# A change to a kernel

A Trainium2 kernel in Tile. Each change is traced through the code before it is run; then its result is given, and at the end why.

## The inputs

From the reference program:

~~~python
D_MODEL = 1024
BATCH = 1
SEQ = 512
DEPTH = 2
DEC_BATCH = 8
DEC_SEQ = 16
PAST_LEN = 128
CHUNK = 64
N_MIXERS = 2
N_A = (DEPTH + 1) // 2
N_B = DEPTH // 2
EPS = 1e-5
EXPAND = 2
D_INNER = EXPAND * D_MODEL
SSM_HEAD_DIM = 64
SSM_HEADS = D_INNER // SSM_HEAD_DIM
SSM_STATE = 128
SSM_GROUPS = 8
HEADS_PER_GROUP = SSM_HEADS // SSM_GROUPS
GN = SSM_GROUPS * SSM_STATE
CONV_WIDTH = 4
CONV_DIM = D_INNER + 2 * GN
SSD_CHUNK = CHUNK
A_PROJ = D_INNER + CONV_DIM + SSM_HEADS
NORM_GROUP = D_INNER // SSM_GROUPS
G_WIDTH = EXPAND * D_MODEL
G_CHUNK = 128
G_GROUPS = 8
G_GROUP_DIM = G_WIDTH // G_GROUPS
B_PROJ = 3 * G_WIDTH
kernel_name = 'hybrid_ssd_gmlp_streaming_step'
_drawn_inputs = setup_inputs
def setup_inputs(seed: int = 0) -> dict:
    key = jax.random.key(seed)
    ks = jax.random.split(key, 20)
    f32 = jnp.float32
    def nrm(k, shape, scale):
        return scale * jax.random.normal(k, shape, f32)
    x_prompt = nrm(ks[0], (BATCH, SEQ, D_MODEL), 1.0)
    x_sample = nrm(ks[1], (DEC_BATCH, DEC_SEQ, D_MODEL), 1.0)
    cache_conv = nrm(ks[2], (N_A, DEC_BATCH, CONV_WIDTH - 1, CONV_DIM), 1.0)
    state_ssm = nrm(ks[3], (N_A, DEC_BATCH, SSM_HEADS, SSM_HEAD_DIM, SSM_STATE), 0.1)
    norm_w = 1.0 + nrm(ks[4], (DEPTH, D_MODEL), 0.1)
    final_norm_w = 1.0 + nrm(ks[5], (D_MODEL,), 0.1)
    a_w_in = nrm(ks[6], (N_A, D_MODEL, A_PROJ), D_MODEL ** -0.5)
    a_conv_w = nrm(ks[7], (N_A, CONV_WIDTH, CONV_DIM), CONV_WIDTH ** -0.5)
    a_conv_b = nrm(ks[8], (N_A, CONV_DIM), 0.02)
    dt0 = jnp.exp(jax.random.uniform(ks[9], (N_A, SSM_HEADS), f32, math.log(1e-3), math.log(1e-1)))
    a_dt_bias = dt0 + jnp.log(-jnp.expm1(-dt0))
    a_log = jnp.log(jax.random.uniform(ks[10], (N_A, SSM_HEADS), f32, 1.0, 16.0))
    a_d = 1.0 + nrm(ks[11], (N_A, SSM_HEADS), 0.1)
    a_norm_w = 1.0 + nrm(ks[12], (N_A, D_INNER), 0.1)
    a_w_out = nrm(ks[13], (N_A, D_INNER, D_MODEL), D_INNER ** -0.5)
    b_w_in = nrm(ks[14], (N_B, D_MODEL, B_PROJ), D_MODEL ** -0.5)
    b_ln_w = 1.0 + nrm(ks[15], (N_B, G_WIDTH), 0.1)
    b_ln_b = nrm(ks[16], (N_B, G_WIDTH), 0.02)
    b_w_sp = nrm(ks[17], (N_B, G_GROUPS, G_CHUNK, G_CHUNK), G_CHUNK ** -0.5)
    b_b_sp = 1.0 + nrm(ks[18], (N_B, G_GROUPS, G_CHUNK), 0.1)
    b_w_out = nrm(ks[19], (N_B, G_WIDTH, D_MODEL), G_WIDTH ** -0.5)
    return {'x_prompt': x_prompt, 'x_sample': x_sample,
            'cache_conv': cache_conv, 'state_ssm': state_ssm,
            'norm_w': norm_w, 'final_norm_w': final_norm_w,
            'a_w_in': a_w_in, 'a_conv_w': a_conv_w, 'a_conv_b': a_conv_b,
            'a_dt_bias': a_dt_bias, 'a_log': a_log, 'a_d': a_d,
            'a_norm_w': a_norm_w, 'a_w_out': a_w_out,
            'b_w_in': b_w_in, 'b_ln_w': b_ln_w, 'b_ln_b': b_ln_b,
            'b_w_sp': b_w_sp, 'b_b_sp': b_b_sp, 'b_w_out': b_w_out}
def setup_inputs(seed=0):
    import zlib
    import numpy as np
    out = dict(_drawn_inputs(seed))
    spreads = {}
    factors = {'b_ln_b': 2.911}
    for name, (base, spread) in spreads.items():
        noise = np.random.default_rng([zlib.crc32(name.encode()), seed]).standard_normal(out[name].shape)
        drawn = base * np.exp(spread * noise) if base else spread * noise
        out[name] = __import__('jax').numpy.asarray(drawn.astype(out[name].dtype))
    for name, factor in factors.items():
        out[name] = (out[name] * factor).astype(out[name].dtype)
    return out
~~~

## The kernel

This version passes the check below.

~~~python
from collections import deque
from contextlib import ExitStack
import concourse.bass as bass
import concourse.tile as tile
from concourse import mybir
from concourse._compat import with_exitstack
F32 = mybir.dt.float32
F32R = mybir.dt.float32r
I32 = mybir.dt.int32
AF = mybir.ActivationFunctionType
ALU = mybir.AluOpType
PSUM = bass.MemoryType.PSUM
P = 128
D = 1024
NT = 640
TT = 5
KD = D // P
HEADS = 32
GROUPS = 8
EPS = 1e-5
STEP = (-2 ** (-13 / 27), 2 ** (-4 / 9), -2 ** (-1 / 3))
SEED = 0x5EF9B8AF - 2 ** 31
HALVES = ((0, 384), (384, 640))
_C = {}
_off = 0
for _n, _w in (("nw0", 8), ("ident", 128), ("dtb", 32), ("alog", 32), ("sel", 32), ("blk", 8),
               ("triP", 128), ("triS", 128), ("sufP", 128), ("sufS", 128),
               ("convw", 128), ("convb", 32), ("dskip", 16), ("anw", 16), ("lnw", 16), ("lnb", 16)):
    _C[_n] = (_off, _off + _w)
    _off += _w
NCST = _off
NCST1 = _C["triP"][0]
@with_exitstack
def hybrid_step(ctx: ExitStack, tc: tile.TileContext, xin, xT0, cst, wdt, cache, wA, wAo, h0in, wB, wBv, wBo,
                lnwb, spc, bsp, nwb, y_out, nconv_out, sspP_out, sspS_out, v_out):
    nc = tc.nc
    V, S, G, T = nc.vector, nc.scalar, nc.gpsimd, nc.tensor
    const = ctx.enter_context(tc.tile_pool(name="const", bufs=1))
    wpool = ctx.enter_context(tc.tile_pool(name="wpool", bufs=3))
    npool = ctx.enter_context(tc.tile_pool(name="npool", bufs=1))
    small = ctx.enter_context(tc.tile_pool(name="small", bufs=4))
    ps_in = ctx.enter_context(tc.tile_pool(name="ps_in", bufs=2, space=PSUM))
    ps_m = ctx.enter_context(tc.tile_pool(name="ps_m", bufs=2, space=PSUM))
    ps_y = ctx.enter_context(tc.tile_pool(name="ps_y", bufs=2, space=PSUM))
    ps_op = ctx.enter_context(tc.tile_pool(name="ps_op", bufs=2, space=PSUM))
    h1 = const.tile([P, TT, D], F32, name="h1")
    csb = const.tile([P, NCST], F32, name="csb")
    ones = const.tile([P, P], F32, name="ones")
    V.memset(ones, 1.0)
    S.activation(small.tile([P, 1], F32, name="pre"), ones[:, 0:1], AF.Exp)
    def C(n):
        a, b = _C[n]
        return csb[:, a:b]
    ident, triP, triS = C("ident"), C("triP"), C("triS")
    def mm(out, lhsT, rhs, start=True, stop=True):
        T.matmul(out, lhsT=lhsT, rhs=rhs, start=start, stop=stop)
    def rsqrt(src, eps, n, src2=None):
        x = small.tile([P, n], F32, name="rx", tag="rx")
        r = small.tile([P, n], F32, name="rr", tag="rr")
        t = small.tile([P, n], F32, name="rt", tag="rt")
        if src2 is None:
            V.tensor_scalar(x, src, eps, None, ALU.add)
        else:
            V.scalar_tensor_tensor(x, src, eps, src2, ALU.add, ALU.add)
        V.tensor_scalar(r.bitcast(I32), x.bitcast(I32), 1, None, ALU.logical_shift_right)
        V.tensor_scalar(r.bitcast(I32), r.bitcast(I32), -1.0, float(0x5F3759DF if n > 1 else SEED), ALU.mult, ALU.add)
        for k in range(3):
            if n > 1:
                V.tensor_tensor(out=t, in0=r, in1=r, op=ALU.mult)
                V.scalar_tensor_tensor(t, t, -0.5, x, ALU.mult, ALU.mult)
                V.scalar_tensor_tensor(r, t, 1.5, r, ALU.add, ALU.mult)
            else:
                V.scalar_tensor_tensor(t, r, r, x, ALU.mult, ALU.mult)
                V.scalar_tensor_tensor(r, t, -3 * STEP[k] ** 2, r, ALU.add, ALU.mult)
        return r
    def wsplit(eng, pool, src, scale=None):
        raw = (pool or wpool).tile([P, 1024], F32, name="raw", tag="raw", bufs=2)
        nc.sync.dma_start(out=raw, in_=src)
        H = wpool.tile([P, 1024], F32R, name="wh", tag="wh", bufs=4)
        L = wpool.tile([P, 1024], F32R, name="wl", tag="wl", bufs=4)
        if scale is None:
            S.copy(out=H, in_=raw)
            eng.tensor_tensor(out=L, in0=raw, in1=H.bitcast(F32), op=ALU.subtract)
        else:
            S.activation(H, raw, AF.Identity, scale=scale)
            V.scalar_tensor_tensor(L, raw, scale, H.bitcast(F32), ALU.mult, ALU.subtract)
        return H, L
    class Stream:
        def __init__(self, srcs, ahead):
            self.srcs, self.ahead, self.got, self.n, self.pools = srcs, ahead, [], 0, {}
        def fill(self, ahead):
            while len(self.got) < min(len(self.srcs), self.n + ahead):
                i = len(self.got)
                self.got.append(wsplit(G if i in on_pool else V, self.pools.get(i), *self.srcs[i]))
        def first(self, n, between):
            raw = wpool.tile([P, 1024], F32, name="raw", tag="raw", bufs=2)
            H = wpool.tile([P, 1024], F32R, name="wh", tag="wh", bufs=4)
            L = wpool.tile([P, 1024], F32R, name="wl", tag="wl", bufs=4)
            for i in range(n):
                sl = slice(i * 1024 // n, (i + 1) * 1024 // n)
                nc.sync.dma_start(out=raw[:, sl], in_=self.srcs[0][0][:, sl])
                between(i)
                S.copy(out=H[:, sl], in_=raw[:, sl])
                V.tensor_tensor(out=L[:, sl], in0=raw[:, sl], in1=H[:, sl].bitcast(F32), op=ALU.subtract)
            self.got.append(None)
            self.n = 1
            return H, L
        def next(self, ahead=None):
            self.fill(1 + (self.ahead if ahead is None else ahead))
            r = self.got[self.n]
            self.got[self.n] = None
            self.n += 1
            return r
    def norm_tiles():
        xH = npool.tile([P, KD, NT], F32R, name="xH", tag="xH")
        xL = npool.tile([P, KD, NT], F32R, name="xL", tag="xL")
        return xH, xL
    def norm_first(zp, rb):
        xH, xL = norm_tiles()
        xt = zp.tile([P, KD, NT], F32, name="xt")
        nc.sync.dma_start(out=csb[:, :8], in_=cst[:, :8])
        nc.sync.dma_start(out=xt[:, 0, :], in_=xT0[0])
        dw = zp.tile([P, KD, HEADS], F32, name="dw")
        nc.sync.dma_start(out=dw, in_=wdt)
        dHL = zp.tile([P, KD, 2, HEADS], F32R, name="dHL")
        S.copy(out=dHL[:, :, 0], in_=dw)
        V.tensor_tensor(out=dHL[:, :, 1], in0=dw, in1=dHL[:, :, 0].bitcast(F32), op=ALU.subtract)
        W = stream.first(2, lambda i: [nc.sync.dma_start(out=xt[:, k, :], in_=xT0[k]) for k in ((1,), range(2, KD))[i]])
        nc.sync.dma_start(out=csb[:, 8:NCST1], in_=cst[:, 8:NCST1])
        acc = [zp.tile([P, NT], F32, name=f"sqa{i}") for i in range(2)]
        for k in range(KD):
            w = C("nw0")[:, k:k + 1]
            S.activation(xH[:, k, :], xt[:, k, :], AF.Identity, scale=w)
            V.scalar_tensor_tensor(xL[:, k, :], xt[:, k, :], w, xH[:, k, :].bitcast(F32), ALU.mult, ALU.subtract)
        stream.fill(1)
        warm = ps_op.tile([P, 512], F32, name="warm", tag="op")
        for _ in range(13):
            mm(warm[:, :P], ones, ones)
        pdt, px0 = [[pool.tile([P, 512], F32, name="pin", tag=tag)[:, :b - a] for a, b in HALVES]
                    for pool, tag in ((ps_y, "y"), (ps_in, "in"))]
        def dt_step(k):
            lw = dHL[:, k].rearrange("p a h -> p (a h)")
            for (a, b), o in zip(HALVES, pdt):
                mm(o[:64], lw, xH[:, k, a:b], start=(k == 0), stop=False)
                mm(o[:64], lw, xL[:, k, a:b], start=False, stop=(k == KD - 1))
        dt_step(0)
        for k in range(KD):
            if k + 1 < KD:
                dt_step(k + 1)
            for h in range(2):
                in_proj_step(W, (xH, xL), px0[h], h, k)
        dtT = zp.tile([64, NT], F32, name="dtT")
        for (a, b), o in zip(HALVES, pdt):
            S.copy(out=dtT[:, a:b], in_=o[:64])
        for k in range(KD):
            if k < 2:
                S.activation(acc[k], xt[:, k, :], AF.Square, scale=1.0 / 32)
            else:
                S.activation(xt[:, k, :], xt[:, k, :], AF.Square, scale=1.0 / 32)
                (V if k % 2 else G).tensor_tensor(out=acc[k % 2], in0=acc[k % 2], in1=xt[:, k, :], op=ALU.add)
        V.tensor_tensor(out=acc[0], in0=acc[0], in1=acc[1], op=ALU.add)
        rs = small.tile([P, TT], F32, name="rs0")
        def fin():
            pms = ps_m.tile([P, TT], F32, name="pms", tag="m")
            for t in range(TT):
                mm(pms[:, t:t + 1], acc[0][:, t * P:(t + 1) * P], ones[:, 0:1])
            V.tensor_copy(rs, rsqrt(pms, EPS, TT))
            ptd = ps_m.tile([P, TT, HEADS], F32, name="ptd", tag="m")
            for t in range(TT):
                mm(ptd[:, t, :], dtT[:, t * P:(t + 1) * P], C("sel")[:64])
            return ptd
        def half(a, b):
            pb = ps_m.tile([P, 512], F32, name="pb", tag="m")
            for t in range(a // P, b // P):
                dg = zp.tile([P, P], F32, name="dg", tag="dg", bufs=2)
                V.tensor_scalar(dg, ident, rs[:, t:t + 1], None, ALU.mult)
                mm(pb[:, t * P - a:(t + 1) * P - a], ones, dg)
            S.copy(out=rb[:, a:b], in_=pb[:, :b - a])
        return (xH, xL), px0, rs, fin, half
    def norm_tile(t, zp, nwt):
        ss = small.tile([P, 1], F32, name="ss")
        xs = zp.tile([P, D], F32, name=f"xs{t}")
        S.activation(xs, h1[:, t, :], AF.Square, scale=1.0 / 32, accum_out=ss)
        rs = rsqrt(ss, EPS, 1)
        V.scalar_tensor_tensor(xs, h1[:, t, :], rs, nwt, ALU.mult, ALU.mult)
        return xs
    def norm_transpose(xHL, t, xs):
        xH, xL = xHL
        tsl = slice(t * P, (t + 1) * P)
        for kk in range(2):
            pt = ps_y.tile([P, 4, P], F32, name="pt", tag="y")
            for k in range(4):
                T.transpose(out=pt[:, k, :], in_=xs[:, (4 * kk + k) * P:(4 * kk + k + 1) * P], identity=ident)
            hv = xH[:, 4 * kk:4 * kk + 4, tsl]
            S.copy(out=hv, in_=pt)
            V.tensor_tensor(out=xL[:, 4 * kk:4 * kk + 4, tsl], in0=pt, in1=hv.bitcast(F32), op=ALU.subtract)
    def in_proj_step(W, xT, o, h, k):
        (wH, wL), (xH, xL) = W, xT
        a, b = HALVES[h]
        ks = slice(k * P, (k + 1) * P)
        mm(o, wH[:, ks], xH[:, k, a:b], start=(k == 0), stop=False)
        mm(o, wH[:, ks], xL[:, k, a:b], start=False, stop=False)
        mm(o, wL[:, ks], xH[:, k, a:b], start=False, stop=(k == KD - 1))
    def token_sums(sq):
        ps = ps_m.tile([P, NT // 4], F32, name="pss", tag="m")
        sv = sq.rearrange("p (t j c) -> p j t c", j=4, c=32)
        for j in range(4):
            mm(ps[32 * j:32 * j + 32].rearrange("p (t c) -> p t c", c=32), ones[:, 0:32], sv[:, j])
        tr = small.tile([P, NT // 4], F32, name="tr", tag="tr", bufs=1)
        V.transpose(out=tr, in_=ps)
        return tr.rearrange("p (t c) -> p t c", c=32)[:, :, 0]
    side = deque()
    def pump(n=1):
        for _ in range(min(n, len(side))):
            side.popleft()()
    def in_proj(W, xT, pool=None, tag="in", at=(1, 3, 5, 7, 9, 11, 13)):
        outs = []
        for h, (a, b) in enumerate(HALVES):
            o = (pool or ps_in).tile([P, 512], F32, name="pin", tag=tag)[:, :b - a]
            outs.append(o)
            for k in range(KD):
                in_proj_step(W, xT, o, h, k)
                if 8 * h + k in at:
                    pump()
        return outs
    def out_proj(Ws, ys, acc, pieces=range(2 * TT), banks="oyoyoyoyoy", after=None, at=(1, 3)):
        for p in pieces:
            t, dh = p // 2, p % 2
            tsl = slice(t * P, (t + 1) * P)
            dsl = slice(dh * 512, (dh + 1) * 512)
            ps = bank(banks[p], "pop")
            n = len(ys)
            for i in range(n):
                (wH, wL), (yH, yL) = Ws[i], ys[i]
                mm(ps, yH[:, tsl], wH[:, dsl], start=(i == 0), stop=False)
                mm(ps, yL[:, tsl], wH[:, dsl], start=False, stop=False)
                mm(ps, yH[:, tsl], wL[:, dsl], start=False, stop=(i == n - 1))
            acc(ps, t, dsl)
            if after is not None:
                after(t, dsl, dh)
            if p in at:
                pump()
    def bank(b, n):
        return {"o": ps_op, "y": ps_y, "m": ps_m}[b].tile([P, 512], F32, name=n, tag={"o": "op"}.get(b, b))
    def split(dst_pool, src, tag, bufs=1):
        y = dst_pool.tile([P, 2, NT], F32R, name="yHL", tag=tag, bufs=bufs)
        S.copy(out=y[:, 0], in_=src)
        V.tensor_tensor(out=y[:, 1], in0=src, in1=y[:, 0].bitcast(F32), op=ALU.subtract)
        return y[:, 0], y[:, 1]
    def wo(g):
        return [(wAo[f], C("anw")[:, f:f + 1]) for f in (2 * g, 2 * g + 1)]
    units, names = [], []
    for g in range(GROUPS):
        part = [("x0", wA[16 + 2 * g]), ("x1", wA[17 + 2 * g])] if g != 1 else []
        part += [("B", wA[32 + g]), ("C", wA[40 + g]), ("z0", wA[2 * g])]
        if 0 < g < GROUPS - 1:
            part += [("o",) + w for w in wo(g - 1)]
        part.append(("z1", wA[2 * g + 1]))
        if g == 0:
            part += [("x0", wA[18]), ("x1", wA[19])]
        names += [p[0] for p in part]
        units += [p[1:] for p in part]
    units += wo(GROUPS - 2) + wo(GROUPS - 1)
    units += [(wBv[i],) for i in range(16)]
    for g in range(GROUPS):
        units += [(wB[f],) for f in (2 * g, 16 + 2 * g)]
        if 0 < g < GROUPS - 1:
            units += [(wBo[f],) for f in (2 * g - 2, 2 * g - 1)]
        units += [(wB[f],) for f in (2 * g + 1, 17 + 2 * g)]
    units += [(wBo[f],) for f in (12, 13, 14, 15)]
    on_pool = {3, 4, 5, 6} | {i for i, n in enumerate(names) if n in ("C","z0")}
    stream = Stream(units, 2)
    with ExitStack() as ca:
        ap = ca.enter_context(tc.tile_pool(name="ap", bufs=1))
        w1 = ca.enter_context(tc.tile_pool(name="w1", bufs=2))
        cp = ExitStack()
        pp = cp.enter_context(tc.tile_pool(name="pp", bufs=1))
        rb = ap.tile([P, NT], F32, name="rb")
        xT, px0, rs, norm_fin, norm_half = norm_first(pp, rb)
        ptds = []
        side.append(lambda: ptds.append(norm_fin()))
        side += [lambda h=h: norm_half(*h) for h in HALVES]
        px1 = in_proj(stream.next(), xT, ps_op, "op", at=(2, 10, 12))
        ptd = ptds[0]
        nc.sync.dma_start(out=csb[:, NCST1:], in_=cst[:, NCST1:])
        cw = ap.tile([P, 160], F32, name="cw")
        V.tensor_scalar(cw, csb[:, _C["convw"][0]:_C["convb"][1]], 0.5, None, ALU.mult)
        nea = ap.tile([P, HEADS], F32, name="nea")
        S.activation(nea, C("alog"), AF.Exp)
        xr = pp.tile([P, TT, HEADS], F32, name="xr")
        for t in range(TT):
            V.scalar_tensor_tensor(xr[:, t], ptd[:, t], rs[:, t:t + 1], C("dtb"), ALU.mult, ALU.add)
        u = pp.tile([P, TT, HEADS], F32, name="u")
        V.scalar_tensor_tensor(u, xr, -1.0, xr, ALU.mult, ALU.min)
        S.activation(u, u, AF.Exp)
        z = pp.tile([P, TT, HEADS], F32, name="z")
        V.tensor_scalar(z, u, 2.0, None, ALU.add)
        V.reciprocal(out=z, in_=z)
        V.tensor_tensor(out=z, in0=u, in1=z, op=ALU.mult)
        z2 = pp.tile([P, TT, HEADS], F32, name="z2")
        V.tensor_tensor(out=z2, in0=z, in1=z, op=ALU.mult)
        V.tensor_scalar(u, z2, 1.0 / 17, None, ALU.mult)
        for d in (15, 13, 11, 9, 7, 5, 3):
            V.scalar_tensor_tensor(u, u, 1.0 / d, z2, ALU.add, ALU.mult)
        V.tensor_scalar(z, z, 2.0, None, ALU.mult)
        V.scalar_tensor_tensor(u, u, 1.0, z, ALU.add, ALU.mult)
        dt = ap.tile([P, TT, HEADS], F32, name="dt")
        V.scalar_tensor_tensor(dt, xr, 0.0, u, ALU.max, ALU.add)
        dtA = pp.tile([P, TT, HEADS], F32, name="dtA")
        V.scalar_tensor_tensor(dtA, dt, -1.0, nea.rearrange("p (o h) -> p o h", o=1).broadcast_to([P, TT, HEADS]),
                               ALU.mult, ALU.mult)
        la = ap.tile([P, TT, HEADS], F32, name="la")
        esu = ap.tile([P, TT, HEADS], F32, name="esu")
        elt = ap.tile([P, HEADS], F32, name="elt")
        etot = ap.tile([P, 12, HEADS], F32, name="etot")
        V.tensor_copy(etot[:, 0:4, :], dtA[:, 0:4, :])
        V.tensor_tensor(out=etot[:, 4:12, :], in0=dtA[:, 4:5, :].broadcast_to([P, 8, HEADS]),
                        in1=C("blk").rearrange("p (b o) -> p b o", o=1).broadcast_to([P, 8, HEADS]), op=ALU.mult)
        dram = ca.enter_context(tc.tile_pool(name="dram", bufs=1, space=bass.MemoryType.DRAM))
        laT = pp.tile([HEADS, 2, NT], F32, name="laT")
        laD = dram.tile([HEADS, 2, NT], F32, name="laD")
        def cum_sums():
            pla = ps_m.tile([P, 2, TT, HEADS], F32, name="pla", tag="m")
            for t in range(TT):
                mm(pla[:, 0, t, :], triS if t == 4 else triP, dtA[:, t, :])
                mm(pla[:, 1, t, :], C("sufS") if t == 4 else C("sufP"), dtA[:, t, :])
            S.copy(out=la, in_=pla[:, 0])
            S.activation(esu, pla[:, 1], AF.Exp)
            S.activation(elt, la[:, 4, :], AF.Exp)
            ptot = ps_op.tile([P, 12, HEADS], F32, name="ptot", tag="op")
            mm(ptot, ones, etot)
            S.activation(etot, ptot, AF.Exp)
        def by_heads(a, b):
            plt = ps_y.tile([HEADS, 512], F32, name="plt", tag="y")
            for t in range(a // P, b // P):
                T.transpose(out=plt[:, t * P - a:(t + 1) * P - a], in_=la[:, t, :], identity=ident)
            S.copy(out=laT[:, 0, a:b], in_=plt[:, :b - a])
            if b == NT:
                S.activation(laT[:, 1], laT[:, 0], AF.Exp)
                nc.sync.dma_start(out=laD, in_=laT)
        def conv_io(g):
            cch = w1.tile([P, 4, 8, 3], F32, name="cch", tag="cch")
            nc.sync.dma_start(out=cch, in_=cache[g])
            return cch, w1.tile([P, 4, 9, 3], F32, name="nconv", tag="nconv")
        def conv_tile(o0, o1, ft, j, cch, nconv):
            xp = w1.tile([P, 667], F32, name="xp", tag="xp")
            xps = xp[:, 515:667].rearrange("p (b j) -> p b j", j=19)
            G.memset(xp[:, 0:3], 0.0)
            G.tensor_copy(out=xps[:, :, 0:3], in_=cch[:, j])
            V.tensor_tensor(out=xp[:, 3:387], in0=o0, in1=rb[:, 0:384], op=ALU.mult)
            V.tensor_tensor(out=xp[:, 387:515], in0=o1[:, 0:128], in1=rb[:, 384:512], op=ALU.mult)
            V.tensor_tensor(out=xps[:, :, 3:19], in0=o1[:, 128:256].rearrange("p (b j) -> p b j", j=16),
                            in1=rb[:, 512:640].rearrange("p (b j) -> p b j", j=16), op=ALU.mult)
            G.tensor_copy(out=nconv[:, j, 0, :], in_=xp[:, 512:515])
            G.tensor_copy(out=nconv[:, j, 1:9, :], in_=xps[:, :, 16:19])
            acc = w1.tile([P, 667], F32, name="acc", tag="acc")
            S.activation(acc[:, 0:664], xp[:, 0:664], AF.Identity, scale=cw[:, 4 * ft:4 * ft + 1],
                         bias=cw[:, 128 + ft:129 + ft])
            for k in range(1, 4):
                V.scalar_tensor_tensor(acc[:, 0:664], xp[:, k:k + 664], cw[:, 4 * ft + k:4 * ft + k + 1], acc[:, 0:664],
                                       ALU.mult, ALU.add)
            xc = w1.tile([P, NT], F32, name="xc", tag="xc", bufs=5)
            accs = acc[:, 515:667].rearrange("p (b j) -> p b j", j=19)[:, :, 0:16]
            xcs = xc[:, 512:].rearrange("p (b j) -> p b j", j=16)
            for o, a in ((xc[:, :512], acc[:, :512]), (xcs, accs)):
                S.activation(o, a, AF.Tanh)
                V.scalar_tensor_tensor(o, o, 1.0, a, ALU.add, ALU.mult)
            return xc
        cio = conv_io(0)
        pB = in_proj(stream.next(), xT, ps_y, "y")
        xcs = [conv_tile(*o, ft, j, *cio) for j, (o, ft) in enumerate(((px0, 0), (px1, 1), (pB, 16)))]
        side += [cum_sums] + [lambda h=h: by_heads(*h) for h in HALVES]
        pC = in_proj(stream.next(), xT, at=(2, 9, 11))
        pump(9)
        cz = ap.tile([P, 4, 2, 2, 16], F32, name="cz")
        V.memset(cz, 0.0)
        cp.close()
        wk = ca.enter_context(tc.tile_pool(name="wk", bufs=2))
        xcs.append(conv_tile(*pC, 24, 3, *cio))
        pend = {}
        for g in range(GROUPS):
            last = g == GROUPS - 1
            hsl = slice(4 * g, 4 * g + 4)
            if g > 1:
                cio = conv_io(g)
                xcs = [conv_tile(*in_proj(stream.next(), xT), 2 * g, 0, *cio)]
                side.append(pss_)
                xcs.append(conv_tile(*in_proj(stream.next(), xT, at=(9,)), 2 * g + 1, 1, *cio))
                pump(9)
            h0 = []
            for i in range(2):
                h_ = wk.tile([P, 4, 4, 64], F32, name="h0", tag="h0", bufs=2)
                nc.sync.dma_start(out=h_, in_=h0in[g, i])
                h0.append(h_)
            xdt = wk.tile([P, TT, 4, 64], F32, name="xdt", tag="xdt", bufs=1)
            xw = wk.tile([P, TT, 4, 64], F32, name="xw", tag="xw", bufs=1)
            Bt = wk.tile([P, TT, P], F32, name="Bt", tag="Bt", bufs=1)
            def to_tokens(j, ta, tb):
                n = tb - ta
                tp = ps_y.tile([P, n, P], F32, name="tp", tag="y")
                for t in range(ta, tb):
                    T.transpose(out=tp[:, t - ta, :], in_=xcs[j][:, t * P:(t + 1) * P], identity=ident)
                if j == 2:
                    S.copy(out=Bt[:, ta:tb, :], in_=tp)
                    if tb == TT:
                        stack_sample()
                else:
                    xv = tp.rearrange("p t (r q) -> p t r q", q=64)
                    h_ = slice(4 * g + 2 * j, 4 * g + 2 * j + 2)
                    r_ = slice(2 * j, 2 * j + 2)
                    dv = dt[:, ta:tb, h_].rearrange("p t (r o) -> p t r o", o=1).broadcast_to([P, n, 2, 64])
                    V.tensor_tensor(out=xdt[:, ta:tb, r_], in0=xv, in1=dv, op=ALU.mult)
                    ev = esu[:, ta:tb, h_].rearrange("p t (r o) -> p t r o", o=1).broadcast_to([P, n, 2, 64])
                    G.tensor_tensor(out=xw[:, ta:tb, r_], in0=xdt[:, ta:tb, r_], in1=ev, op=ALU.mult)
            stk = wk.tile([P, 4, 384], F32R, name="stk", tag="stk", bufs=1)
            stkf = stk.bitcast(F32)
            def stack_sample():
                hl = wk.tile([P, 2, 384], F32R, name="hl", tag="CBm", bufs=1)
                xv, Bv = xw[:, 4].rearrange("p r q -> p (r q)"), Bt[:, 4, :]
                S.copy(out=hl[:, 0, 256:], in_=Bv)
                V.tensor_tensor(out=hl[:, 1, 256:], in0=Bv, in1=hl[:, 0, 256:].bitcast(F32), op=ALU.subtract)
                S.copy(out=hl[:, 0, :256], in_=xv)
                V.tensor_tensor(out=hl[:, 1, :256], in0=xv, in1=hl[:, 0, :256].bitcast(F32), op=ALU.subtract)
                d = dram.tile([P, 2, 384], F32, name="dhl", tag="dhl", bufs=2)
                nc.sync.dma_start(out=d, in_=hl.bitcast(F32))
                dv = d.rearrange("(b s t) c f -> s c t b f", s=2, t=16)
                for s2 in range(2):
                    for c, (xc_, bc) in enumerate(((0, 0), (0, 1), (1, 0), (1, 1))):
                        ps = slice(64 * s2 + 16 * c, 64 * s2 + 16 * c + 16)
                        if xc_ == bc:
                            nc.sync.dma_start(out=stkf[ps], in_=dv[s2, bc])
                        else:
                            nc.sync.dma_start(out=stkf[ps, :, :256], in_=dv[s2, xc_, :, :, :256])
                            nc.sync.dma_start(out=stkf[ps, :, 256:], in_=dv[s2, bc, :, :, 256:])
            Es = {}
            def decay(r):
                h = 4 * g + r
                E_ = Es[r] = wk.tile([P, TT, P], F32, name="E", tag="E", bufs=4)
                nc.sync.dma_start(out=E_.rearrange("p t q -> p (t q)"), in_=laD[h:h + 1, 0, :].broadcast_to([P, NT]))
                for t in range(TT):
                    S.activation(E_[:, t, :], E_[:, t, :], AF.Relu, bias=la[:, t, h:h + 1], scale=-1.0)
                S.activation(E_, E_, AF.Exp, scale=-1.0)
            def queue(j, *rs):
                side.extend([lambda s_=s_: to_tokens(j, *s_) for s_ in ((0, 4), (4, 5))])
                for r in rs:
                    decay(r)
            if g:
                queue(0, *(() if g == 1 else (0,)))
                o = in_proj(stream.next(), xT, ps_m, "m", at=(3, 7, 11, 14))
                xcs.append(conv_tile(*o, 16 + g, 2, *cio))
                queue(1, *(() if g == 1 else (1,)))
                o = in_proj(stream.next(), xT, at=(3, 7, 11, 14))
                xcs.append(conv_tile(*o, 24 + g, 3, *cio))
                queue(2, *((0, 1, 2, 3) if g == 1 else (2, 3)))
            else:
                queue(0, 0)
                queue(1, 1)
                queue(2, 2, 3)
            x0, x1, Bf, Cf = xcs
            if g == 1:
                side.append(pss_)
            xs_ = (x0, x1)
            nc.sync.dma_start(out=nconv_out[g], in_=cio[1])
            def gate_in(at):
                zr = wk.tile([P, NT], F32, name="zr", tag="zr", bufs=2)
                for (a, b), o in zip(HALVES, in_proj(stream.next(), xT, at=at)):
                    V.tensor_tensor(out=zr[:, a:b], in0=o, in1=rb[:, a:b], op=ALU.mult)
                return zr
            zrs = [gate_in((1, 4, 7, 10, 12, 14) if g == 0 else (2, 6, 10, 14))]
            if g == 0:
                zrs.append(gate_in(()))
                for t in range(TT):
                    nc.sync.dma_start(out=h1[:, t, :], in_=xin[t])
            hs = wk.tile([P, 4, 4, 64], F32, name="hs", tag="hs", bufs=1)
            def prompt_states(t2):
                st = ps_op.tile([P, 2, 4, 64], F32, name="st", tag="op")
                for t in (2 * t2, 2 * t2 + 1):
                    mm(st[:, t % 2], Bt[:, t, :], xw[:, t])
                for t in (2 * t2, 2 * t2 + 1):
                    if t == 0:
                        S.copy(out=hs[:, 0], in_=st[:, 0])
                    else:
                        ev = etot[:, t, hsl].rearrange("p (r o) -> p r o", o=1).broadcast_to([P, 4, 64])
                        V.tensor_tensor(out=hs[:, t], in0=hs[:, t - 1], in1=ev, op=ALU.mult)
                        V.tensor_tensor(out=hs[:, t], in0=st[:, t % 2], in1=hs[:, t], op=ALU.add)
                if t2:
                    nc.sync.dma_start(out=sspP_out[g], in_=hs[:, 3])
            yss = wk.tile([P, 4, 64], F32, name="yss", tag="yss", bufs=1)
            def old_states():
                Cs = Cf[:, 512:640].rearrange("p (q e j) -> p q e j", q=4, e=2)
                for e in range(2):
                    V.tensor_copy(cz[:, :, e, e, :], Cs[:, :, e, :])
                yq = ps_op.tile([P, 4, 64], F32, name="yq", tag="op")
                for e in range(2):
                    for q in range(4):
                        mm(yq[32 * q:32 * q + 32], cz[:, q, e].rearrange("p a j -> p (a j)"),
                           h0[q // 2][:, (2 * q + e) % 4], start=(e == 0), stop=(e == 1))
                V.tensor_tensor(out=yss, in0=yq, in1=elt[:, hsl].rearrange("p (r o) -> p r o", o=1).broadcast_to([P, 4, 64]),
                                op=ALU.mult)
                for b in range(8):
                    hv = h0[b // 4][:, b % 4]
                    ev = etot[:, 4 + b, hsl].rearrange("p (r o) -> p r o", o=1).broadcast_to([P, 4, 64])
                    G.tensor_tensor(out=hv, in0=hv, in1=ev, op=ALU.mult)
            CBm = wk.tile([P, TT, P], F32, name="CBm", tag="CBm", bufs=1)
            def cb_prompt():
                cb = ps_m.tile([P, 4, P], F32, name="cb", tag="m")
                for t in range(4):
                    mm(cb[:, t, :], Bf[:, t * P:(t + 1) * P], Cf[:, t * P:(t + 1) * P])
                V.tensor_tensor(out=CBm[:, 0:4, :], in0=cb,
                                in1=triP.rearrange("p (o t) -> p o t", o=1).broadcast_to([P, 4, P]), op=ALU.mult)
            def cb_sample():
                cb = ps_m.tile([P, P], F32, name="cb4", tag="m")
                mm(cb, Bf[:, 512:640], Cf[:, 512:640])
                V.tensor_tensor(out=CBm[:, 4, :], in0=cb, in1=triS, op=ALU.mult)
            ssd = [lambda: prompt_states(0), old_states, cb_prompt, lambda: prompt_states(1), cb_sample]
            if 0 < g < GROUPS - 1:
                Wo = [stream.next(), stream.next()]
                some = lambda a, b: out_proj(Wo, *pend[g - 1], range(a, b), "yyomoooyoo")
                ssd[0]()
                some(0, 1)
                ssd[1]()
                ssd[2]()
                some(1, 2)
                ssd[3]()
                ssd[4]()
                some(2, 5)
            elif last:
                side.extend(ssd)
                zrs.append(gate_in((1, 3, 5, 7, 9, 11, 13)))
                pump(9)
            else:
                side.extend(ssd)
                xin1 = in_proj(stream.next(), xT, at=(1, 3, 5, 8, 10))
                pump(9)
                cio1 = conv_io(1)
            ys = []
            def mask(i):
                for e in range(2):
                    (G if i and (last or e) else V).tensor_tensor(out=Es[2 * i + e], in0=Es[2 * i + e], in1=CBm, op=ALU.mult)
            def pair(i):
                Ms = [Es[2 * i], Es[2 * i + 1]]
                yA = ps_y.tile([P, 512], F32, name="yA", tag="y")
                yB = ps_y.tile([P, 512], F32, name="yB", tag="y")
                ela = wk.tile([P, 384], F32, name="ela", tag="ela", bufs=1)
                for e in range(2):
                    h = 4 * g + 2 * i + e
                    nc.sync.dma_start(out=ela[64 * e:64 * e + 64], in_=laD[h:h + 1, 1, 128:512].broadcast_to([64, 384]))
                for t in range(1, 4):
                    mm(yB[:, t * P:(t + 1) * P], hs[:, t - 1, 2 * i:2 * i + 2, :], Cf[:, t * P:(t + 1) * P])
                mm(yB[:, 0:P], yss[:, 2 * i:2 * i + 2, :], ident, stop=False)
                for e in range(2):
                    mm(yB[64 * e:64 * e + 64, 0:P], xdt[:, 4, 2 * i + e, :], Ms[e][:, 4, :], start=False)
                for t in range(4):
                    for e in range(2):
                        mm(yA[64 * e:64 * e + 64, t * P:(t + 1) * P], xdt[:, t, 2 * i + e, :], Ms[e][:, t, :])
                V.tensor_tensor(out=ela, in0=yB[:, 128:512], in1=ela, op=ALU.mult)
                y = wk.tile([P, NT], F32, name="y", tag="y", bufs=2)
                dsk = C("dskip")[:, 2 * g + i:2 * g + i + 1]
                V.scalar_tensor_tensor(y[:, 512:640], xs_[i][:, 512:640], dsk, yB[:, 0:128], ALU.mult, ALU.add)
                V.scalar_tensor_tensor(y[:, 0:512], xs_[i][:, 0:512], dsk, yA, ALU.mult, ALU.add)
                V.tensor_tensor(out=y[:, 128:512], in0=y[:, 128:512], in1=ela, op=ALU.add)
                ys.append(y)
            def new_states(i, g=g, h0=h0, stk=stk):
                st = [ps_m.tile([P, 2, 4, 64], F32, name="st2", tag="m") for _ in range(2)]
                for q in range(2):
                    for e in range(2):
                        ps = slice(64 * e, 64 * e + 64)
                        mm(st[e][:, q], stk[ps, 2 * i + q, 256:], stk[ps, 2 * i + q, :256])
                hv = h0[i].rearrange("p (q e) r c -> p e q r c", e=2)
                for e in range(2):
                    V.tensor_tensor(out=hv[:, e], in0=st[e], in1=hv[:, e], op=ALU.add)
                nc.sync.dma_start(out=sspS_out[g, i], in_=h0[i])
            yHL = []
            def gate(i):
                y, zr = ys[i], zrs[i]
                th = wk.tile([P, NT], F32, name="th", tag="E", bufs=4)
                S.activation(th, zr, AF.Tanh, scale=0.5)
                V.scalar_tensor_tensor(th, th, 1.0, zr, ALU.add, ALU.mult)
                V.tensor_tensor(out=y, in0=y, in1=th, op=ALU.mult)
                yHL.append(split(npool, y, "xHxL"[2 * i:2 * i + 2]) if last else split(wk, y, f"yg{i}"))
                S.activation(y, y, AF.Square, scale=1.0 / 16)
            def pss_(g=g, ys=ys, yHL=yHL):
                rg = rsqrt(token_sums(ys[0]), 4 * EPS, TT)
                def acc(ps, t, dsl):
                    V.scalar_tensor_tensor(h1[:, t, dsl], ps, rg[:, t:t + 1], h1[:, t, dsl], ALU.mult, ALU.add)
                pend[g] = (yHL, acc)
            states = [lambda q=q, f=new_states: f(q) for q in range(2)]
            mask(0)
            pair(0)
            mask(1)
            if g == 0:
                nxcs = [conv_tile(*xin1, 2, 0, *cio1)]
                side.extend(states)
                nxcs.append(conv_tile(*in_proj(stream.next(), xT, at=(1, 15)), 3, 1, *cio1))
                pair(1)
                gate(0)
                gate(1)
            elif not last:
                some(5, 10)
                pair(1)
                gate(0)
                side.extend(states)
                zrs.append(gate_in((3, 10)))
                pump(9)
                gate(1)
            else:
                gate(0)
                Wo = [stream.next(), stream.next()]
                side.extend(states)
                out_proj(Wo, *pend[g - 1], range(0, 4), "ooyo", at=(0, 3))
                pair(1)
                gate(1)
                out_proj(Wo, *pend.pop(g - 1), range(4, 10))
            V.tensor_tensor(out=ys[0], in0=ys[0], in1=ys[1], op=ALU.add)
            if g == 0:
                xcs, cio = nxcs, cio1
        pss_()
    out_proj([stream.next(), stream.next()], *pend.pop(GROUPS - 1))
    with ExitStack() as cb_:
        bp = cb_.enter_context(tc.tile_pool(name="bp", bufs=1))
        hT = hH, hL = norm_tiles()
        rsb = bp.tile([P, 8, 2, P], F32, name="rsb")
        def row_sums(q, g4):
            pr = ps_m.tile([P, 4, P], F32, name="pr", tag="m")
            mm(pr, ones, spt[:, q, 4 * g4:4 * g4 + 4, :])
            S.copy(out=rsb[:, 4 * g4:4 * g4 + 4, q, :], in_=pr)
        v = bp.tile([P, TT, 4, 512], F32, name="v", tag="v")
        st6 = bp.tile([P, TT, 4, 6], F32, name="st6")
        def v_tile(Wv, vb, t, mid=lambda: None):
            tsl = slice(t * P, (t + 1) * P)
            ps = bank("oomm"[(vb * TT + t) % 4], "pv")
            for k in range(KD):
                wH, wL = Wv[k // 2]
                ws = slice((k % 2) * 512, (k % 2) * 512 + 512)
                mm(ps, hH[:, k, tsl], wH[:, ws], start=(k == 0), stop=False)
                mm(ps, hL[:, k, tsl], wH[:, ws], start=False, stop=False)
                mm(ps, hH[:, k, tsl], wL[:, ws], start=False, stop=(k == KD - 1))
                if k == 3:
                    mid()
                if t == 4 and k % 2:
                    stream.fill(k // 2 + 1)
            S.activation(v[:, t, vb, :], ps, AF.Gelu)
            V.bn_stats(out=st6[:, t, vb, :], in_=v[:, t, vb, :])
            if vb == 3:
                mv = small.tile([P, 2], F32, name="mv")
                V.bn_aggr(out=mv, in_=st6[:, t])
                rs = rsqrt(mv[:, 1:2], EPS, 1)
                for q in range(4):
                    V.tensor_scalar(v[:, t, q, :], v[:, t, q, :], mv[:, 0:1], rs, ALU.subtract, ALU.mult)
        cv = ExitStack()
        rpool = cv.enter_context(tc.tile_pool(name="rpool", bufs=2))
        stream.pools.update({stream.n + i: rpool for i in range(16) if i % 4 > 1})
        with tc.tile_pool(name="xsp", bufs=1) as xsp:
            nw1 = xsp.tile([P, D], F32, name="nw1")
            nc.sync.dma_start(out=nw1, in_=nwb[0])
            Wv = [stream.next(0) for _ in range(4)]
            spt = bp.tile([P, 2, 8, P], F32, name="spt")
            nc.sync.dma_start(out=spt, in_=spc)
            bsb = bp.tile([P, 8, 2, P], F32, name="bsb")
            nc.sync.dma_start(out=bsb, in_=bsp)
            G.memset(spt[64:128, 0, :, 0:64], 0.0)
            fnw_sb = bp.tile([P, D], F32, name="fnw_sb")
            nc.sync.dma_start(out=fnw_sb, in_=nwb[1])
            xss = [norm_tile(t, xsp, nw1) for t in range(2)]
            norm_transpose(hT, 0, xss[0])
            row_sums(0, 0)
            row_sums(0, 1)
            def next_norm(t):
                norm_transpose(hT, t, xss[t])
                if t + 1 < TT:
                    xss.append(norm_tile(t + 1, xsp, nw1))
            for t in range(TT):
                v_tile(Wv, 0, t, (lambda: next_norm(t + 1)) if t + 1 < TT else lambda: None)
        for vb in range(1, 4):
            Wv = [stream.next(0) for _ in range(4)]
            for t in range(TT):
                v_tile(Wv, vb, t)
                if vb == 2 and t < 2:
                    row_sums(1, t)
        cv.close()
        wk = cb_.enter_context(tc.tile_pool(name="wkb", bufs=2))
        def accB(ps, t, dsl):
            V.scalar_tensor_tensor(h1[:, t, dsl], ps, 0.5, h1[:, t, dsl], ALU.mult, ALU.add)
        prev = []
        for g in range(GROUPS):
            yHL = []
            for i in range(2):
                f = 2 * g + i
                if i and 0 < g < GROUPS - 1:
                    out_proj([stream.next(), stream.next()], prev, accB, banks="oommoommoo")
                uu = wk.tile([P, NT], F32, name="uu", tag="uu", bufs=2)
                for (a, b), o in zip(HALVES, in_proj(stream.next(), hT)):
                    S.activation(uu[:, a:b], o, AF.Gelu)
                th = wk.tile([P, NT], F32, name="thb", tag="thb", bufs=1)
                for (a, b), o in zip(HALVES, in_proj(stream.next(), hT)):
                    S.activation(th[:, a:b], o, AF.Tanh, scale=0.5)
                    V.scalar_tensor_tensor(th[:, a:b], th[:, a:b], 1.0, o, ALU.add, ALU.mult)
                V.tensor_tensor(out=uu, in0=uu, in1=th, op=ALU.mult)
                sp = ps_y.tile([P, 4, P], F32, name="sp", tag="y")
                sq = ps_y.tile([P, P], F32, name="sq", tag="y")
                vc = slice((f % 4) * P, (f % 4) * P + P)
                for t in range(4):
                    mm(sp[:, t, :], v[:, t, f // 4, vc], spt[:, 0, g, :])
                mm(sq, v[:, 4, f // 4, vc], spt[:, 1, g, :])
                lw, lb = C("lnw")[:, f:f + 1], C("lnb")[:, f:f + 1]
                qb = wk.tile([P, 2, P], F32, name="qb", tag="qb", bufs=1)
                V.scalar_tensor_tensor(qb, rsb[:, g], lb, bsb[:, g], ALU.mult, ALU.add)
                sb = wk.tile([P, TT, P], F32, name="sb", tag="sb", bufs=1)
                V.scalar_tensor_tensor(sb[:, 0:4], sp, lw, qb[:, 0:1, :].broadcast_to([P, 4, P]), ALU.mult, ALU.add)
                V.scalar_tensor_tensor(sb[:, 4], sq, lw, qb[:, 1, :], ALU.mult, ALU.add)
                if g < 4:
                    vb, vs = f // 2, slice((f % 2) * 256, (f % 2) * 256 + 256)
                    lwb = wk.tile([P, 2, 256], F32, name="lwb", tag="lwb", bufs=1)
                    nc.sync.dma_start(out=lwb, in_=lnwb[vb, :, :, vs])
                    G.tensor_tensor(out=lwb[:, 0], in0=v[:, 4, vb, vs], in1=lwb[:, 0], op=ALU.mult)
                    G.tensor_tensor(out=lwb[:, 0], in0=lwb[:, 0], in1=lwb[:, 1], op=ALU.add)
                    nc.sync.dma_start(out=v_out[:, vb, vs], in_=lwb[:, 0])
                y = uu
                V.tensor_tensor(out=y, in0=uu, in1=sb.rearrange("p a b -> p (a b)"), op=ALU.mult)
                yHL.append(split(wk, y, "yh", 4))
            prev2, prev = prev, yHL
        oo = bp.tile([P, TT, D], F32, name="oo", tag="v")
        ssf = bp.tile([P, TT, 2], F32, name="ssf")
        def final(t, dsl, dh):
            o = oo[:, t]
            S.activation(o[:, dsl], h1[:, t, dsl], AF.Square, scale=1.0 / 32, accum_out=ssf[:, t, dh:dh + 1])
            G.tensor_tensor(out=h1[:, t, dsl], in0=h1[:, t, dsl], in1=fnw_sb[:, dsl], op=ALU.mult)
            if dh == 0:
                return
            r = rsqrt(ssf[:, t, 0:1], EPS, 1, ssf[:, t, 1:2])
            for d in (slice(0, 512), slice(512, 1024)):
                if t >= TT - 2 and d.start:
                    V.tensor_scalar(h1[:, t, d], h1[:, t, d], r, None, ALU.mult)
                else:
                    S.activation(h1[:, t, d], h1[:, t, d], AF.Identity, scale=r)
                nc.sync.dma_start(out=y_out[t, :, d], in_=h1[:, t, d])
        banks = "oommoommoo"
        out_proj([stream.next(), stream.next()], prev2, accB, banks=banks)
        out_proj([stream.next(), stream.next()], prev, accB, banks=banks, after=final)
def _layout(i):
    import numpy as np
    f32 = np.float32
    ac = np.ascontiguousarray
    x = np.concatenate([i["x_prompt"].reshape(512, D), i["x_sample"].reshape(128, D)], 0).reshape(TT, P, D)
    c = np.zeros((P, NCST), f32)
    def put(n, a):
        c[:a.shape[0], _C[n][0]:_C[n][1]] = a
    p = np.arange(P)
    same = (p[:, None] // 16) == (p[None, :] // 16)
    put("ident", np.eye(P, dtype=f32))
    put("triP", (p[:, None] <= p[None, :]).astype(f32))
    put("triS", ((p[:, None] <= p[None, :]) & same).astype(f32))
    put("sufP", (p[:, None] > p[None, :]).astype(f32))
    put("sufS", ((p[:, None] > p[None, :]) & same).astype(f32))
    put("blk", ((p[:, None] // 16) == np.arange(8)[None, :]).astype(f32))
    put("sel", (np.arange(64)[:, None] % 32 == np.arange(32)[None, :]).astype(f32))
    put("nw0", i["norm_w"][0].reshape(KD, P).T)
    put("alog", np.broadcast_to(i["a_log"][0][None, :], (P, HEADS)))
    put("dtb", np.broadcast_to(i["a_dt_bias"][0][None, :], (P, HEADS)))
    put("convw", i["a_conv_w"][0].reshape(4, 32, P).transpose(2, 1, 0).reshape(P, 128))
    put("convb", i["a_conv_b"][0].reshape(32, P).T)
    put("dskip", np.repeat(i["a_d"][0], 64).reshape(16, P).T)
    put("anw", i["a_norm_w"][0].reshape(16, P).T)
    put("lnw", i["b_ln_w"][0].reshape(16, P).T)
    put("lnb", i["b_ln_b"][0].reshape(16, P).T)
    order = np.array([[2 * g, 2 * g + 1, 16 + g, 24 + g] for g in range(GROUPS)])
    cache = i["cache_conv"][0].reshape(8, 3, 32, P).transpose(2, 3, 0, 1)[order].transpose(0, 2, 1, 3, 4)
    def ftiles(w):
        n = w.shape[1] // P
        return w.reshape(KD, P, n, P).transpose(2, 1, 0, 3).reshape(n, P, 1024)
    wA = i["a_w_in"][0]
    h0 = i["state_ssm"][0].reshape(2, 4, GROUPS, 4, 64, P).transpose(2, 0, 5, 1, 3, 4)
    wB = i["b_w_in"][0]
    wBuz = np.concatenate([wB[:, :2048], wB[:, 4096:]], 1)
    wBv = wB[:, 2048:4096].reshape(4, 2, P, 4, 512).transpose(3, 0, 2, 1, 4).reshape(16, P, 1024)
    lnwb = np.stack([i["b_ln_w"][0].reshape(4, 512), i["b_ln_b"][0].reshape(4, 512)], 1)
    lnwb = np.broadcast_to(lnwb[:, None], (4, P, 2, 512))
    wsp = i["b_w_sp"][0]
    spc = np.zeros((P, 2, 8, P), f32)
    spc[:, 0] = wsp.transpose(2, 0, 1)
    ws = wsp[:, :16, :16].transpose(2, 0, 1)
    for b in range(8):
        spc[16 * b:16 * b + 16, 1, :, 16 * b:16 * b + 16] = ws
    bsp = np.stack([i["b_b_sp"][0], np.tile(i["b_b_sp"][0][:, :16], (1, 8))], 1)
    bsp = np.broadcast_to(bsp[None], (P, 8, 2, P))
    nwb = np.broadcast_to(np.stack([i["norm_w"][1], i["final_norm_w"]])[:, None, :], (2, P, D))
    return {k: ac(a) for k, a in dict(
        xin=x, xT0=x.reshape(NT, D).T.reshape(KD, P, NT), cst=c, wdt=wA[:, 6144:].reshape(KD, P, HEADS).transpose(1, 0, 2), cache=cache, wA=ftiles(wA[:, :6144]), wAo=i["a_w_out"][0].reshape(16, P, D), h0in=h0,
        wB=ftiles(wBuz), wBv=wBv, wBo=i["b_w_out"][0].reshape(16, P, D), lnwb=lnwb, spc=spc, bsp=bsp, nwb=nwb).items()}
_OUTS = [("y", (TT, P, D)), ("nconv", (GROUPS, P, 4, 9, 3)), ("sspP", (GROUPS, P, 4, 64)),
         ("sspS", (GROUPS, 2, P, 4, 4, 64)), ("vs", (P, 4, 512))]
def kernel(**inputs):
    import numpy as np
    import concourse.bacc as _bacc
    import concourse.tile as _tile
    from concourse import mybir as _mybir
    from concourse.bass_utils import run_bass_kernel_spmd as _run
    arrays = _layout({k: np.asarray(a) for k, a in inputs.items()})
    nc = _bacc.Bacc("TRN2", target_bir_lowering=False, num_devices=1)
    args = [nc.dram_tensor(n, a.shape, _mybir.dt.from_np(a.dtype), kind="ExternalInput").ap() for n, a in arrays.items()]
    for n, shape in _OUTS:
        args.append(nc.dram_tensor("out_" + n, shape, F32, kind="ExternalOutput").ap())
    with _tile.TileContext(nc) as tc, tc.manual_schedule(engines={_mybir.EngineType.PE}):
        hybrid_step(tc, *args)
    r = _run(nc, [arrays], core_ids=[0]).results[0]
    y, nconv, sspP, sspS, vs = (np.asarray(r["out_" + n]) for n, _ in _OUTS)
    y = y.reshape(NT, D)
    order = np.array([[2 * g, 2 * g + 1, 16 + g, 24 + g] for g in range(GROUPS)])
    raw = np.empty((9, 3, 32, P), np.float32)
    raw[:, :, order] = nconv.transpose(3, 4, 0, 2, 1)
    nconv = raw.reshape(9, 3, 4096)
    sspP = sspP.transpose(0, 2, 3, 1).reshape(1, 1, HEADS, 64, P)
    sspS = sspS.transpose(1, 3, 0, 4, 5, 2).reshape(1, 8, HEADS, 64, P)
    ac = np.ascontiguousarray
    return (ac(y[:512].reshape(1, 512, D)), ac(y[512:].reshape(8, 16, D)), ac(nconv[0:1][None]), ac(sspP),
            ac(nconv[1:][None]), ac(sspS), ac(vs.reshape(1, 8, 16, 2048)))
~~~

## The check

Each version is built for the chip and then run in the instruction-level simulator with its race detector on. The run must end, and the outputs must be finite and agree with the reference within bounds. A version can fail by a data race, a semaphore race, a deadlock, NaN or inf, wrong values, a read of memory that it has not written, or a refusal by the build. The simulator fills memory that was never written with NaN and refuses most reads of bytes that still belong to an earlier tile. Tile gives a tile its slot at its first write; tiles of one tag take their slots in the order in which the code first writes them, while other ready work may be reordered; a deadlock over slots is found when the kernel is built.

## Change 1, to the kernel above

~~~diff
--- before.py
+++ after.py
@@ -242,13 +242,17 @@
                 pump()
     def bank(b, n):
         return {"o": ps_op, "y": ps_y, "m": ps_m}[b].tile([P, 512], F32, name=n, tag={"o": "op"}.get(b, b))
-    def split(dst_pool, src, tag, bufs=1):
-        y = dst_pool.tile([P, 2, NT], F32R, name="yHL", tag=tag, bufs=bufs)
-        S.copy(out=y[:, 0], in_=src)
-        V.tensor_tensor(out=y[:, 1], in0=src, in1=y[:, 0].bitcast(F32), op=ALU.subtract)
+    def split(dst_pool, src, tag, scale=None):
+        y = dst_pool.tile([P, 2, NT], F32R, name="yHL", tag=tag, bufs=1)
+        if scale is None:
+            S.copy(out=y[:, 0], in_=src)
+            V.tensor_tensor(out=y[:, 1], in0=src, in1=y[:, 0].bitcast(F32), op=ALU.subtract)
+        else:
+            S.activation(y[:, 0], src, AF.Identity, scale=scale)
+            V.scalar_tensor_tensor(y[:, 1], src, scale, y[:, 0].bitcast(F32), ALU.mult, ALU.subtract)
         return y[:, 0], y[:, 1]
     def wo(g):
-        return [(wAo[f], C("anw")[:, f:f + 1]) for f in (2 * g, 2 * g + 1)]
+        return [(wAo[f],) for f in (2 * g, 2 * g + 1)]
     units, names = [], []
     for g in range(GROUPS):
         part = [("x0", wA[16 + 2 * g]), ("x1", wA[17 + 2 * g])] if g != 1 else []
@@ -268,7 +272,7 @@
             units += [(wBo[f],) for f in (2 * g - 2, 2 * g - 1)]
         units += [(wB[f],) for f in (2 * g + 1, 17 + 2 * g)]
     units += [(wBo[f],) for f in (12, 13, 14, 15)]
-    on_pool = {3, 4, 5, 6} | {i for i, n in enumerate(names) if n in ("C","z0")}
+    on_pool = {3, 4, 5, 6} | {i for i, n in enumerate(names) if n in ("C","z0","o")}
     stream = Stream(units, 2)
     with ExitStack() as ca:
         ap = ca.enter_context(tc.tile_pool(name="ap", bufs=1))
@@ -577,7 +581,8 @@
                 S.activation(th, zr, AF.Tanh, scale=0.5)
                 V.scalar_tensor_tensor(th, th, 1.0, zr, ALU.add, ALU.mult)
                 V.tensor_tensor(out=y, in0=y, in1=th, op=ALU.mult)
-                yHL.append(split(npool, y, "xHxL"[2 * i:2 * i + 2]) if last else split(wk, y, f"yg{i}"))
+                w = C("anw")[:, 2 * g + i:2 * g + i + 1]
+                yHL.append(split(npool, y, "xHxL"[2 * i:2 * i + 2], w) if last else split(wk, y, f"yg{i}", w))
                 S.activation(y, y, AF.Square, scale=1.0 / 16)
             def pss_(g=g, ys=ys, yHL=yHL):
                 rg = rsqrt(token_sums(ys[0]), 4 * EPS, TT)
@@ -729,7 +734,7 @@
                 return
             r = rsqrt(ssf[:, t, 0:1], EPS, 1, ssf[:, t, 1:2])
             for d in (slice(0, 512), slice(512, 1024)):
-                if t >= TT - 2 and d.start:
+                if t == TT - 1 and d.start:
                     V.tensor_scalar(h1[:, t, d], h1[:, t, d], r, None, ALU.mult)
                 else:
                     S.activation(h1[:, t, d], h1[:, t, d], AF.Identity, scale=r)
~~~

### Trace

1. The diff, hunk by hunk.
   - `split`: the fourth parameter changes from `bufs=1` to `scale=None`. The tile call now always has `bufs=1`, and a scaled branch is added (ScalarE `activation`, VectorE `scalar_tensor_tensor`).
   - `wo(g)`: drops the `C("anw")` scale, so `wsplit` takes its unscaled branch for the output weights of the first mixer.
   - `on_pool`: indices named `"o"` are added, so their subtract goes to GpSimd.
   - `gate`: passes `w = C("anw")[:, 2 * g + i:...]` as fourth argument to `split`, tags `xH`/`xL` in `npool` or `yg0`/`yg1` in `wk`.
   - `final`: `t >= TT - 2` becomes `t == TT - 1`, so for t = 3 the upper half goes to ScalarE.

2. Is moving the norm weight from `wAo` to y mathematically the same? `wAo[f]` is [128, 1024] with inner feature 128f + p on partition p, and `C("anw")` column f holds the weight of that feature. `ys[i]` in group g has features of f = 2g + i on its partitions. The matmul contracts over partitions, so scaling either operand's row p gives the same product. For g = 3, i = 1, the column is 7 and the weight tile is `wAo[7]`. The columns agree.

3. Does the norm statistic pick up the weight by mistake? `S.activation(y, y, AF.Square, scale=1.0 / 16)` still reads y, and `split` writes only the new tile `y[:, 0]`, `y[:, 1]` (its local name) and not `src`. The squares come from the unscaled y. This closes.

4. Are the new operands legal in `split` with an AP scale? `S.activation(y[:, 0], src, AF.Identity, scale=w)` has a [128, 1] SBUF fp32 scale. `scalar_tensor_tensor` has in0 = src, in1 = H, both in SBUF starting at partition 0, so the differing-quadrant case does not arise. Who writes `w`? `nc.sync.dma_start(out=csb[:, NCST1:], ...)` is issued after `px1`, long before the first `gate` at g = 0, and `anw` lies above `triP`. The bytes are written first. L = src*w - H, where H is the rounded src*w, so H + L is the scaled value.

5. GpSimd on the `"o"` units: `names` gets one entry per unit in `part`, including `("o",) + w`. With `w` now a 1-tuple, `("o", wAo[f])`, `p[1:]` is `(wAo[f],)`. `names` and `units` stay aligned. `wsplit(G, pool, src)` runs `S.copy(out=H, in_=raw)` and `G.tensor_tensor(out=L, in0=raw, in1=H..., op=subtract)`. All are in SBUF, which GpSimd may access, and no PSUM operand occurs. The tail `wo(6) + wo(7)` units have indices beyond `names` and remain on VectorE. The slot counts `raw` 2, `wh` 4, `wl` 4 are unchanged. This closes.

6. The `final` hunk: for t = 3 and d = 512..1024 the branch is now `S.activation(h1..., AF.Identity, scale=r)`. The same form already serves t = 0..2, with r a [128, 1] tile. The function is the same product. It closes as a change of engine.

7. Who else calls `split`? Two callers exist. `gate` was updated. The second mixer has `yHL.append(split(wk, y, "yh", 4))`, which no hunk touches. Formerly 4 bound to `bufs`. Now the positional order is `(dst_pool, src, tag, scale)`, so `scale = 4` and the tile is made with `bufs=1`. Two consequences must be followed: slots and values.

8. Slots of tag `yh` in `wkb`. The explicit `bufs=1` overrides the pool's 2, leaving one slot. First trips:
   - g = 0, i = 0: tile A0 is written by `S.activation(y[:, 0], ...)` and the VectorE subtract. A0 takes the only slot.
   - g = 0, i = 1: the condition `i and 0 < g < GROUPS - 1` is false. Tile B0 is requested under the same tag, and its first write needs A0's slot released.
   - Who reads A0? `prev = yHL = [A0, B0]` after g = 0. The first reader is `out_proj([stream.next(), stream.next()], prev, accB, ...)` at g = 1, i = 1.

9. Could A0 be released before B0 is needed? In `out_proj`, for piece p = 0 (t = 0, dh = 0), the loop `for i in range(n)` with n = 2 issues three matmuls from `ys[0]` = A0, then three from `ys[1]` = B0. Piece p = 1 reads A0 again, and so on to p = 9. A0's last reader is in piece 9, after the B0 matmuls of pieces 0 to 8. PE runs in the written order, since `tc.manual_schedule(engines={...PE})` is set and the Trainium skill's TensorE page states that matmuls start and complete in program order. So A0's release needs piece 9, piece 9 needs piece 0's matmul on B0, that needs B0's write, and B0's write needs A0's slot.

10. Can reordering on other engines break this cycle? Every edge is a data dependence, a slot dependence or PE's fixed order. Moving ScalarE or VectorE work changes none of them. Could B0 be first written ahead of A0? The tiles of one tag are first written in code order, and the reverse would also fail, since piece 0 reads both tiles. The cycle holds on every schedule.

11. Other tags with forced `bufs=1`: `yg0`, `yg1`, `xH`, `xL` had the default 1 before, so nothing changes there. For `yg0`, group g's tile is written in `gate(0)` after `some(5, 10)` has issued every matmul on group g - 1's pair. For g = 7, `gate(0)` uses `xH` from `npool`, whose previous holder is the normed input, last read by the last `in_proj` in `gate_in`, which is issued earlier in PE order. Those tags have no cycle.

12. Values, in case slots did not matter: with `scale = 4`, H + L = 4y in the second mixer, while `accB` still multiplies by 0.5. Its contribution to `h1` would be four times too large and `y_out` would be wrong. This fault is only reached if the kernel runs.

13. Space: `yh` shrinks from four tiles of 2 * 640 * 4 = 5120 bytes to one, and no other tag grows. No overflow follows.

14. Ranking: the one-slot cycle on `yh` is certain and is found while slots are assigned in the build, before any execution. The factor of 4 is equally certain but would appear only in output values. The edits to the first mixer and to `final` close. The forecast is a deadlock over the `yh` slot, met between A0 and B0 of the second mixer's group 0.

Verdict before the run: it deadlocks (chance of passing: 2 in 100).

### Result

The version deadlocked.

~~~text
DeadlockException: Deadlock detected!
Tile yHL_7586 (needed by I-7587, InstActivation from kernel.py::251) is waiting for a slot of tag 'yh' of pool 'wkb' (bufs=1); all of that tag's slots are held by yHL_7444.
Tile wh_7826 (needed by I-7828, InstTensorCopy from kernel.py::82) is waiting for a slot of tag 'wh' (without tag= or offset=, a tile's tag is its name) of pool 'wpool' (bufs=4); all of that tag's slots are held by wh_7592, wh_7651, wh_7733, wh_7739.
Tile qb_8093 (needed by I-8094, InstTensorScalarPtr from kernel.py::712) is waiting for a slot of tag 'qb' (without tag= or offset=, a tile's tag is its name) of pool 'wkb' (bufs=1); all of that tag's slots are held by qb_7951.
Tile raw_7966 (needed by I-7967, InstDMACopy from kernel.py::78) is waiting for a slot of tag 'raw' (without tag= or offset=, a tile's tag is its name) of pool 'wpool' (bufs=2); all of that tag's slots are held by raw_7824, raw_7883.
If the tiles on a line above must be live at the same time, raise bufs= for their tag or give some of them another tag.
  line 808, in kernel: with _tile.TileContext(nc) as tc, tc.manual_schedule(engines={_mybir.EngineType.PE}):
~~~

## Trying a fix

Steps 7 to 9 found it: yHL_7586 is B0, yHL_7444 is A0, holding the sole `yh` slot (bufs=1). The `wh`, `raw` and `qb` waits follow from that stall. The repair must restore four slots and keep the 4 from becoming `scale`, step 12's second fault.

~~~diff
--- before.py
+++ after.py
@@ -243,6 +243,6 @@
     def bank(b, n):
         return {"o": ps_op, "y": ps_y, "m": ps_m}[b].tile([P, 512], F32, name=n, tag={"o": "op"}.get(b, b))
-    def split(dst_pool, src, tag, scale=None):
-        y = dst_pool.tile([P, 2, NT], F32R, name="yHL", tag=tag, bufs=1)
+    def split(dst_pool, src, tag, scale=None, bufs=1):
+        y = dst_pool.tile([P, 2, NT], F32R, name="yHL", tag=tag, bufs=bufs)
         if scale is None:
             S.copy(out=y[:, 0], in_=src)
@@ -723,5 +723,5 @@
                 y = uu
                 V.tensor_tensor(out=y, in0=uu, in1=sb.rearrange("p a b -> p (a b)"), op=ALU.mult)
-                yHL.append(split(wk, y, "yh", 4))
+                yHL.append(split(wk, y, "yh", bufs=4))
             prev2, prev = prev, yHL
         oo = bp.tile([P, TT, D], F32, name="oo", tag="v")
~~~

With bufs=4, `yh` again holds two groups' pairs, and with `scale` left at None the second mixer's split is the passing kernel's, unscaled. Space returns to that kernel's total of four 5120-byte slots. The first mixer keeps bufs=1 and its moved weight. The remaining risk is a fault hidden in the GpSimd subtracts of the `o` units or the scaled split; both use operand forms already present, so a pass is likely. Chance of passing: 94 in 100.

The patched version passed the check.

The pass confirms that `bufs=4` with `scale` left `None` ends the stall and that step 12's factor of 4 is gone; the patched version was not run on a chip. It cures the fault and gives up only the change's fixed `bufs=1` in `split`. That the repair must restore four slots was too strict: the reported cycle asks for two, one for A0 and one for B0. Four is the count of the passing kernel, and no run tested two or three. The weight on y, the GpSimd subtracts and the `final` edit are kept and passed together; no run tested any of them alone.

## Why change 1 failed

The deciding rule, from the code and the build's message, is that tiles of one tag that are live together need that many slots. Before the change, the positional 4 bound to `bufs`: a pair in use in `out_proj` and the next group's pair fitted together, and `split` had no scale for that 4 to reach.

On a chip. The build stops while the instructions are being ordered, so no program exists and nothing reaches a chip.

The trace in hindsight. The forecast was right. Step 7 decided it by looking for callers that no hunk touches; steps 8 to 10 hold and carry it to the cycle. The message confirms the tag, the pool `wkb` and bufs=1.

Step 12's second fault is real in the code but was never run, since the build stopped first. The patched version does not have it, because the second mixer's call passes no scale. The edits closed in steps 2 to 6 all stand in the patched version, whose pass supports them together and not one by one.

To carry over. When a helper's positional parameter is replaced by one of another meaning, find every caller the diff leaves alone and bind its arguments by position; where the lost argument was a slot count, count how many tiles of that tag are live together.
